# A change to a kernel

A Trainium2 kernel in Tile for eight cores. Each change is traced through the code before it is run; then its result is given, and at the end why.

## The inputs

From the reference program:

~~~python
D_MODEL = 1024
BATCH = 1
SEQ = 512
DEPTH = 1
N_META = 16
CONV_DIM = 512
CONV_WIDTH = 31
RET_HEADS = 4
RET_DK = 128
RET_DV = 256
RET_CHUNK = 128
ROPE_BASE = 10000.0
PEER_HEADS = 8
PEER_NKEYS = 128
PEER_NEXPERTS = PEER_NKEYS * PEER_NKEYS
PEER_DKEY = 256
PEER_TOPK = 16
PEER_BLOCK = 256
EPS = 1e-6
QK_W = RET_HEADS * RET_DK
V_W = RET_HEADS * RET_DV
IN_COLS = 2 * CONV_DIM + 2 * QK_W + 2 * V_W + 2 * D_MODEL
SPLIT_POINTS = (
    CONV_DIM,
    2 * CONV_DIM,
    2 * CONV_DIM + QK_W,
    2 * CONV_DIM + 2 * QK_W,
    2 * CONV_DIM + 2 * QK_W + V_W,
    2 * CONV_DIM + 2 * QK_W + 2 * V_W,
    2 * CONV_DIM + 2 * QK_W + 2 * V_W + D_MODEL,
)
kernel_name = "hybrid_conv_retention_peer_block"
_drawn_inputs = setup_float32
def setup_float32(seed: int = 0) -> dict:
    key = jax.random.key(0)
    ks = jax.random.split(key, 20)
    f32 = jnp.float32
    nrm = lambda k, shape, s: jax.random.normal(k, shape, f32) * s
    return {
        "x": nrm(ks[0], (BATCH, SEQ, D_MODEL), 1.0),
        "meta_tokens": nrm(ks[1], (N_META, D_MODEL), 1.0),
        "norm_mix_g": 1.0 + nrm(ks[2], (DEPTH, D_MODEL), 0.01),
        "w_in": nrm(ks[3], (DEPTH, D_MODEL, IN_COLS), D_MODEL ** -0.5),
        "conv_dw_w": nrm(ks[4], (DEPTH, CONV_WIDTH, CONV_DIM), CONV_WIDTH ** -0.5),
        "conv_dw_b": nrm(ks[5], (DEPTH, CONV_DIM), 0.01),
        "conv_ln_g": 1.0 + nrm(ks[6], (DEPTH, CONV_DIM), 0.01),
        "conv_ln_b": nrm(ks[7], (DEPTH, CONV_DIM), 0.01),
        "conv_proj_w": nrm(ks[8], (DEPTH, CONV_DIM, D_MODEL), CONV_DIM ** -0.5),
        "ret_proj_w": nrm(ks[9], (DEPTH, V_W, D_MODEL), V_W ** -0.5),
        "w_out": nrm(ks[10], (DEPTH, D_MODEL, D_MODEL), D_MODEL ** -0.5),
        "norm_ffn_g": 1.0 + nrm(ks[11], (DEPTH, D_MODEL), 0.01),
        "peer_w_q": nrm(ks[12], (DEPTH, D_MODEL, PEER_HEADS * PEER_DKEY), D_MODEL ** -0.5),
        "peer_sub_keys": nrm(ks[13], (DEPTH, PEER_HEADS, 2, PEER_NKEYS, PEER_DKEY // 2), (PEER_DKEY // 2) ** -0.5),
        "peer_u": nrm(ks[14], (DEPTH, PEER_NEXPERTS, D_MODEL), D_MODEL ** -0.5),
        "peer_v": nrm(ks[15], (DEPTH, PEER_NEXPERTS, D_MODEL), 0.5),
        "norm_final_g": 1.0 + nrm(ks[16], (D_MODEL,), 0.01),
    }
def setup_float32(seed=0):
    import zlib
    import numpy as np
    out = dict(_drawn_inputs(seed))
    spreads = {}
    factors = {'conv_dw_b': 7.789,
     'conv_ln_g': 53.616,
     'conv_ln_b': 56.031,
     'norm_final_g': 187.903,
     'norm_mix_g': 8.53,
     'norm_ffn_g': 21.161}
    for name, (base, spread) in spreads.items():
        noise = np.random.default_rng([zlib.crc32(name.encode()), seed]).standard_normal(out[name].shape)
        drawn = base * np.exp(spread * noise) if base else spread * noise
        out[name] = __import__('jax').numpy.asarray(drawn.astype(out[name].dtype))
    for name, factor in factors.items():
        out[name] = (out[name] * factor).astype(out[name].dtype)
    return out
def setup_inputs():
    return {k: jnp.asarray(v).astype(jnp.bfloat16) for k, v in setup_float32(0).items()}
~~~

## The kernel

This version passes the check below. Parts that the changes do not touch are left out, as marked.

~~~python
import numpy as np
import ml_dtypes
from concourse import bass, mybir
F32 = mybir.dt.float32
F16 = mybir.dt.float16
BF = mybir.dt.bfloat16
U16 = mybir.dt.uint16
AF = mybir.ActivationFunctionType
OP = mybir.AluOpType
AX = mybir.AxisListType
EIGHT = ("core_a", "core_b", "hbm")
G8 = [list(range(8))]
EPS = 1e-6
NEG = -3.0e38
ET = mybir.EngineType
BLOCKS = [(0, 1, 16), (1, 2, 8), (2, 4, 5), (4, 8, 3), (8, 16, 1)]
NC_ = sum((b - a) * n for a, b, n in BLOCKS)
def input_shard_spec():
    return {
        "conv_dw_w": (None, None, EIGHT),
        "conv_dw_b": (None, EIGHT),
        "peer_w_q": (None, None, EIGHT),
        "peer_sub_keys": (None, EIGHT, None, None, None),
        "peer_u": (None, EIGHT, None),
        "peer_v": (None, EIGHT, None),
    }
def _consts():
    half = 64
    freqs = (10000.0 ** (-np.arange(half, dtype=np.float32) / half)).astype(np.float32)
    ang = np.arange(528, dtype=np.float32)[None, :] * np.concatenate([freqs, freqs])[:, None]
    cos, sin = np.cos(ang), np.sin(ang)
    sin[:64] *= -1.0
    iota = np.tile(np.arange(128, dtype=np.float32), (128, 1))
    ident = np.eye(128, dtype=np.float32)
    perm = np.roll(np.eye(128, dtype=np.float32), 64, axis=1)
    idst = np.tile(np.eye(64, dtype=np.float32), (2, 1))
    sel = np.zeros((128, 3, 240), np.float32)
    for q in range(3):
        for k in range(16):
            sel[q * 16 + k, q, 112 + k] = 1.0
    ca = np.concatenate([cos, sin, perm, idst], axis=1).astype(np.float16)
    cb = np.concatenate([iota, sel.reshape(128, 720)], axis=1).astype(np.float16)
    p, f = np.arange(128)[:, None], np.arange(528)[None, :]
    ms = []
    for h in range(4):
        lg = np.log(1.0 - 2.0 ** (-5.0 - h))
        ms.append(np.where(f >= p, np.exp(lg * np.maximum(f - p, 0)), 0.0) * 128 ** -0.5)
    return ca, cb, np.concatenate(ms, 0).astype(ml_dtypes.bfloat16), ident
def kernel(tc, ins, outs):
    nc = tc.nc
    out = outs[0]
    V, S, P, T, SY = nc.vector, nc.scalar, nc.gpsimd, nc.tensor, nc.sync
    x, meta = ins["x"], ins["meta_tokens"]
    ca_np, cb_np, ms_np, id_np = _consts()
    ca_d = nc.inline_tensor(ca_np, "ca")
    cb_d = nc.inline_tensor(cb_np, "cb")
    ms_d = nc.inline_tensor(ms_np, "retmask")
    idb_d = nc.inline_tensor(id_np.astype(ml_dtypes.bfloat16), "identb")
    idh_d = nc.inline_tensor(id_np.astype(np.float16), "identh")
    with tc.sbuf_pool(name="sb", bufs=1) as sb, tc.psum_pool(name="ps", bufs=8) as pp:
        def bank(shape, dt=F32, name="bank"):
            return pp.tile(shape, dt, name=name, tag="bank")
        def t2k(shape, dt, name):
            return sb.tile(shape, dt, name=name, tag="t2", bufs=5)
        def t1k(shape, dt, name):
            return sb.tile(shape, dt, name=name, tag="t1", bufs=8)
        turn = [0]
        sent = []
        NOSYNC = mybir.DependencyInfo(mybir.DependencyClass.NoSync, mybir.DependencyReason.DATA)
        def xchg(dst, src, **kw):
            red = "reduce" in kw
            turn[0] += 1
            with tc.collective(replica_groups=G8, shared_outs=[dst], shared_ins=[src] if red else [], sems=1, stream=turn[0] % 4) as cc:
                (recv,) = cc.sems
                n = cc.remote_dma_broadcast_einops(dst, src, remote_sem=recv, **kw)
                if sent:
                    tc.add_manual_dep(cc.last_trigger.ins, sent[-1].ins.name, NOSYNC, reason="send in turn")
                sent.append(cc.last_trigger)
                cc.wait_inc(recv, n, acquire=[dst], acquire_for_writing=[src] if red else [])
        pid = SY.partition_id()
        SYNC = mybir.DependencyInfo(mybir.DependencyClass.Sync, mybir.DependencyReason.DATA)
        def after(a, b):
            tc.add_manual_dep(a.ins, b.ins.name, SYNC, reason="pace the loads")
        paced = []
        def pload(dst, src, gate=None, ahead=3):
            d = SY.dma_start(out=dst, in_=src)
            if gate is not None:
                after(d, gate)
            if len(paced) >= ahead:
                after(d, paced[-ahead])
            paced.append(d)
        man = tc.manual_schedule(engines={ET.PE, ET.SP, ET.Activation, ET.DVE})
        man.__enter__()
        eps = sb.tile([128, 1], F32, name="eps")
        V.memset(eps[:], EPS)
        junk = sb.tile([128, 1], F32, name="junk")
        def table(f):
            S.activation(junk[:], eps[:], f)
        table(AF.Sqrt)
        wrm = sb.tile([128, 512], BF, name="wrm", tag="t1", bufs=8)
        V.memset(wrm[:], 0.0)
        def warm(n):
            pw = bank([128, 512])
            for _ in range(n):
                T.matmul(pw[:], lhsT=wrm[:, 0:128], rhs=wrm[:], start=True, stop=True)
        xall = sb.tile([128, 5, 1024], BF, name="xall", tag="T16a")
        xsq = sb.tile([128, 5, 1024], BF, name="xsq", tag="T16b")
        XO = [1, 2, 3, 4, 0]
        for i in XO:
            n = 16 if i == 0 else 128
            SY.dma_start(out=xall[:n, i, :], in_=meta[:, :] if i == 0 else x[0, (i - 1) * 128 : i * 128, :])
        idh = sb.tile([128, 128], F16, name="idh")
        S.dma_start(out=idh[:], in_=idh_d[:, :])
        idb = sb.tile([128, 128], BF, name="idb")
        S.dma_start(out=idb[:], in_=idb_d[:, :])
        ca = sb.tile([128, ca_np.shape[1]], F16, name="ca")
        cosT, sinT, perm, idst = [ca[:, a:b] for a, b in ((0, 528), (528, 1056), (1056, 1184), (1184, 1248))]
        cb = sb.tile([128, cb_np.shape[1]], F16, name="cb")
        iota = cb[:, 0:128]
        sel = cb[0:48, 128:848].rearrange("p (q c) -> p q c", q=3)
        mhalf = sb.tile([128, 1], F32, name="mhalf")
        V.memset(mhalf[:], -0.5)
        vr1 = sb.tile([8, 128], BF, name="vr1")
        S.dma_start(out=vr1[:], in_=ins["norm_mix_g"][0, :].rearrange("(k p) -> k p", p=128))
        cwr = sb.tile([16, 128], BF, name="cwr")
        V.memset(cwr[:], 0.0)
        cw = ins["conv_dw_w"][0]
        P.dma_start(out=cwr[:, 0:64], in_=cw[0:31:2, :])
        P.dma_start(out=cwr[0:15, 64:128], in_=cw[1:31:2, :])
        vr64 = sb.tile([17, 64], BF, name="vr64")
        P.dma_start(out=vr64[0:8], in_=ins["conv_ln_g"][0, :].rearrange("(k p) -> k p", p=64))
        P.dma_start(out=vr64[8:16], in_=ins["conv_ln_b"][0, :].rearrange("(k p) -> k p", p=64))
        P.dma_start(out=vr64[16:17], in_=ins["conv_dw_b"][0, :].rearrange("(k p) -> k p", p=64))
        vr2 = sb.tile([16, 128], BF, name="vr2")
        P.dma_start(out=vr2[0:8], in_=ins["norm_ffn_g"][0, :].rearrange("(k p) -> k p", p=128))
        P.dma_start(out=vr2[8:16], in_=ins["norm_final_g"][:].rearrange("(k p) -> k p", p=128))
        def vflip(src, k, p, name, dt=BF):
            t = sb.tile([p, k], dt, name=name)
            pt = bank([p, k], BF)
            T.transpose(pt[:], src, idb[:k, :k])
            V.tensor_copy(t[:], pt[:])
            return t
        def ones(k, m, v, dt, name):
            t = sb.tile([k, m], dt, name=name)
            V.memset(t[:], v)
            return t
        o512h = ones(64, 64, 1.0 / 512, F16, "o512h")
        o512c = ones(64, 1, 1.0 / 512, BF, "o512c")
        o1c = ones(128, 1, 1.0, BF, "o1c")
        o1f = ones(64, 128, 1.0, F32, "o1f")
        o1b = ones(128, 128, 1.0, BF, "o1b")
        eps64 = ones(128, 1, EPS / 64, F32, "eps64")
        hp = sb.tile([128, 544], F16, name="hp")
        V.memset(hp[:], 0.0)
        def isqrt(dst, src, scale, bias):
            S.activation(dst, src, AF.Sqrt, scale=scale, bias=bias)
            V.reciprocal(dst, dst)
        w_in = ins["w_in"][0].rearrange("(k p) n -> p k n", p=128)
        wg = sb.tile([128, 8, 896], BF, name="wg", tag="T16d")
        cols = [
# ... lines 161 to 168 left out
        uT = sb.tile([128, 8, 16, 128], BF, name="uT")
        ud = ins["peer_u"][0].rearrange("(a p) d -> p a d", p=128)
        urs = {}
        def uload(a, gate=None):
            if a % 4 == 0:
                big = a == 8
                urs[a // 4] = sb.tile([128, 4, 1024], BF, name="ur", tag="T16d" if big else "E8", bufs=1 if big else 2)
            pload(urs[a // 4][:, a % 4, :], ud[:, a, :], gate=gate)
        done = [0]
        def utrans():
            a = done[0]
            done[0] += 1
            pt = bank([128, 8, 128], BF)
            for k in range(8):
                T.transpose(pt[:, k, :], urs[a // 4][:, a % 4, k * 128 : (k + 1) * 128], idb[:])
            return a, pt
        def uevac(a, pt, e=None):
            (e or (V.tensor_copy if a % 2 == 0 else S.copy))(uT[:, :, a, :], pt[:])
        def ufill(n, e=None):
            for _ in range(n):
                uevac(*utrans(), e)
        for j, (o, sl, n) in enumerate(cols):
            SY.dma_start(out=wg[:, :, o : o + n], in_=w_in[:, :, sl])
            if j == 3:
                SY.dma_start(out=ca[:], in_=ca_d[:, :])
        rmask = sb.tile([128, 528], BF, name="rmask")
        SY.dma_start(out=rmask[:], in_=ms_d[bass.ds((pid // 2) * 128, 128), :])
        xo = t2k([64, 1024], BF, "xo")
        SY.dma_start(out=xo[:], in_=x[0, bass.ds(pid * 64, 64), :])
        kr = t2k([128, 2, 128], BF, "kr")
        SY.dma_start(out=kr[:], in_=ins["peer_sub_keys"][0, 0].rearrange("q k d -> k q d"))
        xnT = sb.tile([128, 8, 528], F16, name="xnT", tag="X8", bufs=1)
        rss = {}
        def xstat(i):
            n = 16 if i == 0 else 128
            ss = sb.tile([128, 1], F32, name="ss", tag="ss", bufs=5)
            if i == 1:
                V.scalar_tensor_tensor(xsq[:n, i, :], xall[:n, i, :], 1.0, xall[:n, i, :], OP.mult, OP.mult, accum_out=ss[:n])
            else:
                S.activation(xsq[:n, i, :], xall[:n, i, :], AF.Square, accum_out=ss[:n])
            rs = sb.tile([128, 1], F32, name="rs", tag="rs", bufs=5)
            S.activation(rs[:n], ss[:n], AF.Sqrt, scale=1.0 / 1024, bias=eps[:n])
            rss[i] = rs
        for i in XO[:4]:
            xstat(i)
        drs = {}
        def xdiag(i):
            n = 16 if i == 0 else 128
            drs[i] = sb.tile([128, 128], F16, name="dr", tag="dr", bufs=3)
            V.reciprocal(rss[i][:n], rss[i][:n])
            (V if i in (1, 2) else P).tensor_scalar(drs[i][:n, :n], idh[:n, :n], rss[i][:n], None, OP.mult)
        def xmm(i):
            n = 16 if i == 0 else 128
            pts = [bank([128, 4, 128]) for _ in range(2)]
            for kk in range(8):
                T.matmul(pts[kk // 4][:, kk % 4, :n], lhsT=xall[:n, i, kk * 128 : (kk + 1) * 128], rhs=drs[i][:n, :n], start=True, stop=True)
            return pts
        def xev(i, pts, hf):
            n = 16 if i == 0 else 128
            o = 0 if i == 0 else 16 + (i - 1) * 128
            pt = pts[hf]
            if i in (3, 4) and hf == 1:
                for k in range(4):
                    kk = 4 * hf + k
                    S.activation(xnT[:, kk, o : o + n], pt[:, k, :n], AF.Copy, scale=g1f[:, kk : kk + 1])
            else:
                V.tensor_tensor(xnT[:, 4 * hf : 4 * hf + 4, o : o + n], pt[:, :, :n], g1T[:, 4 * hf : 4 * hf + 4].unsqueeze(2).to_broadcast([128, 4, n]), OP.mult)
        warm(9)
        xdiag(XO[0])
        g1T = vflip(vr1[:], 8, 128, "g1T")
        g1f = sb.tile([128, 8], F32, name="g1f")
        V.tensor_copy(g1f[:], g1T[:])
        zka = []
        def zk_half(h):
            if h == 0:
                zka.append(bank([128, 512]))
            for k in range(8):
                T.matmul(zka[0][:, 256 * h : 256 * h + 256], lhsT=wg[:, k, 256:384], rhs=xnT[:, k, 16 + 256 * h : 272 + 256 * h], start=(k == 0), stop=(k == 7))
        x1 = xmm(1)
        warm(2)
        xdiag(2)
        x2 = xmm(2)
        warm(1)
        xev(1, x1, 0)
        xev(1, x1, 1)
        xdiag(3)
        x3 = xmm(3)
        warm(1)
        xev(2, x2, 0)
        xev(2, x2, 1)
        xdiag(4)
        x4 = xmm(4)
        zk_half(0)
        xev(3, x3, 0)
        xev(3, x3, 1)
        xev(4, x4, 0)
        xev(4, x4, 1)
        dg = t2k([128, 16, 64], F16, "dg")
        cbf = sb.tile([64, 1], F32, name="cbf")
        cp = sb.tile([64, 8, 1024], BF, name="cp", tag="T16a")
        cpd = ins["conv_proj_w"][0].rearrange("(r p) n -> p r n", p=64)
        rp = sb.tile([128, 8, 1024], BF, name="rp", tag="T16b")
        rpd = ins["ret_proj_w"][0].rearrange("(r p) n -> p r n", p=128)
        wo = sb.tile([128, 8, 1024], BF, name="wo", tag="T16c")
        wod = ins["w_out"][0].rearrange("(r p) n -> p r n", p=128)
        wq = sb.tile([128, 8, 256], BF, name="wq")
        wqd = ins["peer_w_q"][0].rearrange("(k p) n -> p k n", p=128)
        for c in range(4):
            pload(rp[:, 2 * c : 2 * c + 2, :], rpd[:, 2 * c : 2 * c + 2, :])
# ... lines 278 to 286 left out
        kT = sb.tile([128, 2, 128], BF, name="kT")
        xoT = sb.tile([128, 8, 64], BF, name="xoT")
        def zT(o, lo=16, hi=528, mid=None):
            a = bank([128, hi - lo])
            for k in range(8):
                T.matmul(a[:], lhsT=wg[:, k, o : o + 128], rhs=xnT[:, k, lo:hi], start=(k == 0), stop=(k == 7))
                if k == 3 and mid is not None:
                    mid()
            return a
        def rot(zz):
            dst = t1k([128, 528], F16, "rotd")
            t1 = t1k([128, 528], F16, "rtmp1")
            t2 = t1k([128, 528], F16, "rtmp2")
            def piece(a, b):
                V.tensor_tensor(t2[:, a:b], zz[:, a:b], cosT[:, a:b], OP.mult)
                sw = bank([128, 512])
                T.matmul(sw[:, : b - a], lhsT=perm, rhs=zz[:, a:b], start=True, stop=True)
                V.tensor_tensor(t1[:, a:b], sw[:, : b - a], sinT[:, a:b], OP.mult)
                V.tensor_tensor(dst[:, a:b], t1[:, a:b], t2[:, a:b], OP.add)
            return dst, piece
        xstat(XO[4])
        zk_half(1)
        zk = t1k([128, 528], F16, "zz")
        S.copy(zk[:, 16:528], zka[0][:])
        table(AF.Tanh)
        wT = vflip(cwr[:], 16, 128, "wT")
        v64 = vflip(vr64[:], 17, 64, "v64")
        lgT, lbT = v64[:, 0:8], v64[:, 8:16]
        V.tensor_copy(cbf[:], v64[:, 16:17])
        v2 = vflip(vr2[:], 16, 128, "v2")
        g2T, gfT = v2[:, 0:8], v2[:, 8:16]
        xdiag(0)
        V.scalar_tensor_tensor(dg[:], idst.unsqueeze(1).to_broadcast([128, 16, 64]), 0.5, wT[:].unsqueeze(2).to_broadcast([128, 16, 64]), OP.mult, OP.mult)
        za = zT(0)
        tb = t1k([64, 528], F16, "tb")
        S.activation(tb[:, 16:528], za[64:128, :], AF.Tanh, scale=0.5)
        x0 = xmm(0)
        kr_, krot = rot(zk)
        krot(16, 528)
        xev(0, x0, 0)
        xev(0, x0, 1)
        zqp = zT(128)
        zkb = zT(256, 0, 16)
        zb = zT(0, 0, 16)
        zq = t1k([128, 528], F16, "zz")
        S.copy(zq[:, 16:528], zqp[:])
        S.copy(zk[:, 0:16], zkb[:])
        S.activation(tb[:, 0:16], zb[64:128, :], AF.Tanh, scale=0.5)
        V.scalar_tensor_tensor(hp[0:64, 30:542], tb[:, 16:528], 1.0, za[0:64, :], OP.add, OP.mult)
        jt = [(0, 16)] + [(16 + 128 * m, 128) for m in range(4)]
        vv = sb.tile([128, 5, 128], BF, name="vv")
        def vproj(i):
            j0, n = jt[i]
            pv = bank([128, 128])
            for k in range(8):
                T.matmul(pv[:n, :], lhsT=xnT[:, k, j0 : j0 + n], rhs=wg[:, k, 384:512], start=(k == 0), stop=(k == 7))
            S.copy(vv[:n, i, :], pv[:n, :])
        vproj(0)
        vproj(1)
        qr_, qrot = rot(zq)
        qrot(16, 528)
        krot(0, 16)
        V.scalar_tensor_tensor(hp[0:64, 14:30], tb[:, 0:16], 1.0, zb[0:64, :], OP.add, OP.mult)
        for i in range(2, 5):
            vproj(i)
        sc = sb.tile([128, 5, 512], BF, name="sc", tag="E5", bufs=1)
        for i in (1, 2, 3, 4, 0):
            j0, n = jt[i]
            lo = 0 if i == 0 else 128 * (i - 1)
            w = 512 - lo
            ps = bank([128, 512])
            T.matmul(ps[:n, :w], lhsT=kr_[:, j0 : j0 + n], rhs=qr_[:, 16 + lo : 528], start=True, stop=True)
            mk = rmask[:n, 16:528] if i == 0 else rmask[:, 0:w]
            V.tensor_tensor(sc[:n, i, :w], ps[:n, :w], mk, OP.mult)
            if i == 1:
                V.tensor_copy(hp[64:128, 13:541], hp[0:64, 14:542])
        e8 = lambda ap: ap.rearrange("p (s t) -> p s t", s=8)
        pc = bank([64, 512])
        for j in range(16):
            T.matmul(pc[:], lhsT=dg[:, j, :], rhs=hp[:, 2 * j : 2 * j + 512], start=(j == 0), stop=(j == 15))
        cvs = t1k([64, 512], F16, "cvs")
        S.activation(cvs[:], pc[:], AF.Identity, bias=cbf[:])
        cvr = t1k([64, 8, 64], F16, "cvr")
        xchg(cvr[:], cvs[:], rearrange="R p (S t) -> S p R t", sizes={"S": 8})
        po = bank([128, 512])
        for i, (j0, n) in enumerate(jt):
            lo = 0 if i == 0 else 128 * (i - 1)
            w = 512 - lo
            T.matmul(po[:, lo:512], lhsT=vv[:n, i, :], rhs=sc[:n, i, :w], start=(i == 0), stop=(i == 4))
        os_ = t1k([128, 512], BF, "os")
        S.copy(os_[:], po[:])
        orc = t1k([128, 8, 64], BF, "orc")
        xchg(orc[:], os_[:], rearrange="R p (S t) -> S p R t", sizes={"S": 8})
        ga = zT(512)
        gs = t1k([128, 512], F16, "gs")
        S.activation(gs[:], ga[:], AF.Tanh, scale=0.5)
        sgg = t1k([128, 8, 64], BF, "sgg")
        pm = bank([64, 64])
        for r in range(8):
            T.matmul(pm[:], lhsT=o512h[:], rhs=cvr[:, r, :], start=(r == 0), stop=(r == 7))
        mean = sb.tile([64, 64], F16, name="mean")
        V.tensor_copy(mean[:], pm[:])
        xc = t1k([64, 8, 64], F16, "xc")
        bc64 = lambda ap: ap.unsqueeze(1).to_broadcast([64, 8, 64])
        V.tensor_tensor(xc[:], cvr[:], bc64(mean[:]), OP.subtract)
        V.scalar_tensor_tensor(sgg[:], e8(gs[:]), 1.0, e8(ga[:]), OP.add, OP.mult)
        grc = t1k([128, 8, 64], BF, "grc")
        xchg(grc[:], sgg[:], rearrange="R p S t -> S p R t")
        sq = t1k([64, 8, 64], BF, "sq")
        S.activation(sq[:], xc[:], AF.Square)
        xg = t2k([64, 8, 64], F32, "xg")
        V.tensor_tensor(xg[:], xc[:], lgT.unsqueeze(2).to_broadcast([64, 8, 64]), OP.mult)
        sqo = t1k([128, 8, 64], BF, "sqo")
        S.activation(sqo[:], orc[:], AF.Square)
        snd = t2k([128, 8, 2, 64], F16, "snd")
        rv = sb.tile([64, 1], F32, name="rv")
        r4 = sb.tile([64, 4], F32, name="r4")
        dv = sb.tile([64, 64], F32, name="dv")
        d4 = sb.tile([64, 4, 64], F32, name="d4", tag="t1", bufs=8)
        rso = bank([128, 4, 64])
        def lnvar():
            pv_ = bank([64, 1])
            for r in range(8):
                T.matmul(pv_[:], lhsT=sq[:, r, :], rhs=o512c[:], start=(r == 0), stop=(r == 7))
            V.tensor_scalar(rv[:], pv_[:], EPS, None, OP.add)
            P.tensor_tensor(rv[:], rv[:], mhalf[:64], OP.pow)
            V.tensor_scalar(dv[:], idh[:64, :64], rv[:], None, OP.mult)
        def rsob():
            V.tensor_tensor(d4[:], idh[:64, :64].unsqueeze(1).to_broadcast([64, 4, 64]), r4[:].unsqueeze(2).to_broadcast([64, 4, 64]), OP.mult)
            T.matmul(rso[:], lhsT=o1f[:], rhs=d4[:], start=True, stop=True)
        def gate(hf, mid):
            a = zT(640 + 128 * hf, mid=mid)
            S.activation(snd[:, :, hf, :], e8(a[:]), AF.Tanh, scale=0.5)
        gate(0, lnvar)
        pbc = bank([64, 64])
        T.matmul(pbc[:], lhsT=o1f[:, :64], rhs=dv[:], start=True, stop=True)
        pm2 = bank([64, 4])
        for h in range(4):
            for q in range(2):
                T.matmul(pm2[:, h : h + 1], lhsT=sqo[:, 2 * h + q, :], rhs=o1c[:], start=(q == 0), stop=(q == 1))
        V.tensor_scalar(r4[:], pm2[:], 1.0 / 64, 4 * EPS, OP.mult, OP.add)
        P.tensor_tensor(r4[:], r4[:], mhalf[:64].to_broadcast([64, 4]), OP.pow)
        V.tensor_tensor(xg[:], xg[:], bc64(pbc[:]), OP.mult)
        xl = t1k([64, 8, 64], F16, "xl")
        V.tensor_tensor(xl[:], xg[:], lbT.unsqueeze(2).to_broadcast([64, 8, 64]), OP.add)
        th_ = t1k([64, 8, 64], F16, "th_")
        S.activation(th_[:], xl[:], AF.Tanh, scale=0.5)
        gate(1, None)
        rsob()
        rcv = sb.tile([128, 8, 2, 64], F16, name="rcv")
        xchg(rcv[:], snd[:], rearrange="R p S q t -> S p R q t")
        og = t2k([128, 8, 64], F32, "og")
        V.tensor_tensor(og[:], orc[:], grc[:], OP.mult)
        q4 = lambda ap: ap.rearrange("p (h q) t -> p h q t", q=2)
        oa = t1k([128, 8, 64], F16, "oa")
        V.tensor_tensor(q4(oa[:]), q4(og[:]), rso[:].unsqueeze(2).to_broadcast([128, 4, 2, 64]), OP.mult)
        cva = t1k([64, 8, 64], F16, "cva")
        V.scalar_tensor_tensor(cva[:], th_[:], 1.0, xl[:], OP.add, OP.mult)
        table(AF.Sqrt)
        for a in range(8, 12):
            uload(a)
        pt = bank([128, 2, 128], BF)
        for j in range(2):
            T.transpose(pt[:, j, :], kr[:, j, :], idb[:])
        S.copy(kT[:], pt[:])
        pt = bank([128, 8, 64], BF)
        for k in range(8):
            T.transpose(pt[:, k, :], xo[:, k * 128 : (k + 1) * 128], idb[:64, :64])
        S.copy(xoT[:], pt[:])
        m1 = t2k([128, 8, 64], F32, "m1")
        m2 = t2k([128, 8, 64], F32, "m2")
        mg = t1k([128, 8, 64], F16, "mg")
        as8 = lambda ap: ap.rearrange("p (r q) t -> p r q t", q=2)
        prt = bank([128, 8, 64])
        def rproj(m0, m1_):
            for m in range(m0, m1_):
                for r in range(8):
                    T.matmul(prt[:, m, :], lhsT=rp[:, r, m * 128 : (m + 1) * 128], rhs=oa[:, r, :], start=(r == 0), stop=(r == 7))
        rproj(0, 8)
        V.scalar_tensor_tensor(as8(m2[:]), rcv[:, 4:8], 1.0, as8(prt[:]), OP.add, OP.mult)
        pcv = [bank([128, 4, 64]) for _ in range(2)]
        for m in range(8):
            for r in range(8):
                T.matmul(pcv[m // 4][:, m % 4, :], lhsT=cp[:, r, m * 128 : (m + 1) * 128], rhs=cva[:, r, :], start=(r == 0), stop=(r == 7))
        for hf in range(2):
            sl = slice(4 * hf, 4 * hf + 4)
            V.scalar_tensor_tensor(as8(m1[:, sl]), rcv[:, 2 * hf : 2 + 2 * hf], 1.0, as8(pcv[hf][:]), OP.add, OP.mult)
            V.scalar_tensor_tensor(mg[:, sl], m1[:, sl], 0.5, m2[:, sl], OP.mult, OP.add)
        h2 = sb.tile([128, 8, 64], F32, name="h2")
        hg = t1k([128, 8, 64], F16, "hg")
        s2 = t1k([128, 8, 64], BF, "s2")
        xa = sb.tile([128, 8, 8, 64], F16, name="xa", tag="X8", bufs=1)
        ufill(2, S.copy)
        phs = [bank([128, 4, 64]) for _ in range(2)]
        for m in range(8):
            for r in range(8):
                T.matmul(phs[m // 4][:, m % 4, :], lhsT=wo[:, r, m * 128 : (m + 1) * 128], rhs=mg[:, r, :], start=(r == 0), stop=(r == 7))
        for hf in range(2):
            sl = slice(4 * hf, 4 * hf + 4)
            V.scalar_tensor_tensor(h2[:, sl], phs[hf][:], 0.5, xoT[:, sl], OP.mult, OP.add)
            V.scalar_tensor_tensor(hg[:, sl], h2[:, sl], 0.125, g2T[:, sl].unsqueeze(2).to_broadcast([128, 4, 64]), OP.mult, OP.mult)
            S.activation(s2[:, sl], h2[:, sl], AF.Square)
            xchg(xa[:, :, sl, :], hg[:, sl], repeat="R p m t -> S p R m t")
        ufill(1, V.tensor_copy)
# ... lines 491 to 493 left out
        r2 = sb.tile([128, 64], F32, name="r2")
        S.activation(r2[:], pr2[:], AF.Sqrt, scale=1.0 / 65536, bias=eps64[:])
        r2h = sb.tile([128, 64], F16, name="r2h")
        V.reciprocal(r2[:], r2[:])
        V.tensor_copy(r2h[:], r2[:])
        r2b = t1k([128, 8, 64], F16, "r2b")
        xchg(r2b[:], r2h[:], repeat="R p t -> S p R t")
        table(AF.Gelu_apprx_tanh)
        ufill(11 - done[0])
        for a in range(12, 16):
            uload(a, sent[-1])
        pload(cb[:], cb_d[:, :])
        vt = sb.tile([128, 16, 1024], BF, name="vt")
        vd = ins["peer_v"][0].rearrange("(a p) d -> p a d", p=128)
        for a in range(8):
            pload(vt[:, 2 * a : 2 * a + 2, :], vd[:, 2 * a : 2 * a + 2, :], gate=None)
        qT = sb.tile([128, 2, 4, 8, 16], F16, name="qT", tag="t2", bufs=5)
        for p in range(2):
            pq = bank([128, 8, 64])
            for k in range(8):
                T.matmul(pq[:], lhsT=wq[:, k, p * 128 : (p + 1) * 128], rhs=xa[:, :, k, :], start=(k == 0), stop=(k == 7))
            for k in range(4) if p else ():
                V.tensor_tensor(xa[:, :, k, :], xa[:, :, k, :], r2b[:], OP.mult)
            grj = lambda ap: ap.rearrange("p r (g j) -> p r g j", g=4)
            V.tensor_tensor(qT[:, p].rearrange("p g r j -> p r g j"), grj(pq[:]), grj(r2b[:]), OP.mult)
        for k in range(4, 8):
            V.tensor_tensor(xa[:, :, k, :], xa[:, :, k, :], r2b[:], OP.mult)
        ufill(1, S.copy)
        ss_ = sb.tile([128, 4, 2, 128], F32, name="skeys", tag="E5", bufs=1)
        for g in range(4):
            pS = bank([128, 2, 128])
            for p in range(2):
                T.matmul(pS[:, p, :], lhsT=qT[:, p, g].rearrange("p r j -> p (r j)"), rhs=kT[:, p, :], start=True, stop=True)
            S.copy(ss_[:, g], pS[:])
        ufill(2, S.copy)
        pe = sb.tile([128, 16, 8, 64], F16, name="pe", tag="T16c")
        an = [0]
        def act(n):
            for _ in range(n):
                a = an[0]
                an[0] += 1
                pa = bank([128, 8, 64])
                for k in range(8):
                    T.matmul(pa[:], lhsT=uT[:, k, a, :], rhs=xa[:, :, k, :], start=(k == 0), stop=(k == 7))
                S.activation(pe[:, a], pa[:], AF.Gelu_apprx_tanh)
                if done[0] < 16:
                    ufill(1, S.copy)
        def tk(shape, dt, name, bufs=2):
            return sb.tile(shape, dt, name=name, tag="tk_" + name, bufs=bufs)
        iota54 = iota[:, 0:NC_]
        t16s, idxs, c16s, eids, mks, vals = {}, {}, {}, {}, {}, {}
        def top16(vals_, idx_, srcs, tmp):
            n = range(len(srcs))
            for j in n:
                V.max(vals_[j][:, 0:8], srcs[j])
            for j in n:
                V.max_index(idx_[j][:, 0:8], vals_[j][:, 0:8], srcs[j])
            for j in n:
                V.match_replace(tmp[j], vals_[j][:, 0:8], srcs[j], NEG)
            for j in n:
                V.max(vals_[j][:, 8:16], tmp[j])
            for j in n:
                V.max_index(idx_[j][:, 8:16], vals_[j][:, 8:16], tmp[j])
        scr = sb.tile([128, 4096], F32, name="scr", tag="T16b")
        GP = [(j, p) for j in range(2) for p in range(2)]
        def keymax(th):
# ... lines 560 to 565 left out
            ia = tk([128, 2, 16], F32, "ia")
            P.tensor_scalar(ia[:], idx[:, :, 0, :], 128.0, None, OP.mult)
            eid = scr[:, 3072 + 256 * th : 3072 + 256 * th + 2 * NC_].rearrange("p (j n) -> p j n", j=2)
            o = 0
            for a, b, n in BLOCKS:
                r = b - a
                sh = [128, 2, r, n]
                P.tensor_tensor(eid[:, :, o : o + r * n].rearrange("p j (r n) -> p j r n", r=r), ia[:, :, a:b].unsqueeze(3).to_broadcast(sh), idx[:, :, 1, 0:n].unsqueeze(2).to_broadcast(sh), OP.add)
                o += r * n
            t16s[th], eids[th] = t16, eid
        def candmax(th):
# ... lines 577 to 579 left out
            for a, b, n in BLOCKS:
                r = b - a
                sh = [128, 2, r, n]
                V.tensor_tensor(cand[:, :, o : o + r * n].rearrange("p j (r n) -> p j r n", r=r), t16[:, :, 0, a:b].unsqueeze(3).to_broadcast(sh), t16[:, :, 1, 0:n].unsqueeze(2).to_broadcast(sh), OP.add)
                o += r * n
            c16 = tk([128, 2, 16], F32, "c16")
# ... lines 586 to 589 left out
            pf = tk([128, 32, 2], F16, "pf")
            V.tensor_copy(pf[:], p16[:].rearrange("p j k -> p (j k)").unsqueeze(2).to_broadcast([128, 32, 2]))
            mk = tk([128, 32, NC_], F16, "mk", 1)
            h = NC_ // 2
            v4 = lambda ap: ap.rearrange("p k (i j) -> p k i j", j=2)
            V.tensor_tensor(v4(mk[:]), v4(iota54.unsqueeze(1).to_broadcast([128, 32, NC_])), pf[:].unsqueeze(2).to_broadcast([128, 32, h, 2]), OP.is_equal)
            mk2 = scr[:, 0 : 32 * NC_].rearrange("p (j k n) -> p j k n", j=2, k=16)
            for j in range(2):
                P.tensor_tensor(mk2[:, j], mk[:, 16 * j : 16 * j + 16, :], eids[th][:, j].unsqueeze(1).to_broadcast([128, 16, NC_]), OP.mult)
            mks[th] = mk2
        exs = {}
        def expo(th):
            c16 = c16s[th]
            ng = tk([128, 2], F32, "ng")
            V.tensor_scalar(ng[:], c16[:, :, 0], -1.0, None, OP.mult)
            ex = tk([128, 2, 16], F32, "ex")
            zs = tk([128, 2], F32, "zs")
            for j in range(2):
                S.activation(ex[:, j], c16[:, j], AF.Exp, bias=ng[:, j : j + 1], accum_out=zs[:, j : j + 1])
            exs[th] = (ex, zs)
        def decode(th):
# ... lines 611 to 623 left out
        wrb = sb.tile([128, 2, 8, 16, 32], F16, name="wrb", tag="T16a")
        def sendhk(th):
            pt = bank([48, 2, 128], F16)
            hv = tk([48, 8, 32], F16, "hv")
            for j in range(2):
                T.transpose(pt[:, j, :], vals[th][:, j].rearrange("p q k -> p (q k)"), idh[:])
            V.tensor_copy(hv[:].rearrange("p s (j t) -> p s j t", j=2), pt[:].rearrange("p j (s t) -> p s j t", s=8))
            hr = tk([48, 8, 32], F16, "hr")
            xchg(hr[:], hv[:], rearrange="R p S t -> S p R t")
            hrs[th] = hr
        def spread(th):
            hk = bank([128, 3, 32])
            for q in range(3):
                for h in range(8):
                    T.matmul(hk[:, q, :], lhsT=sel[:, q, 112 - 16 * h : 240 - 16 * h], rhs=hrs[th][:, h, :], start=(h == 0), stop=(h == 7))
            h_ = tk([128, 3, 32, 2], F16, "hsd")
            V.tensor_copy(h_[:], hk[:].unsqueeze(3).to_broadcast([128, 3, 32, 2]))
            hsd[th] = h_
        def hot(th, t0, t1, stages=(0, 1, 2)):
            sh = [128, 16, 64, 2]
            if 0 in stages:
                ABs[th, t0] = sb.tile([128, 2, 16, 128], F16, name="AB", tag="E8", bufs=2)
# ... lines 646 to 648 left out
            A, B = v(ABs[th, t0][:, 0]), v(ABs[th, t0][:, 1])
# ... lines 650 to 657 left out
        def wmm(th, b0, b1):
            if b0 == 0:
                wss[th] = sb.tile([128, 8, 16, 32], F16, name="ws", tag="T16d")
# ... lines 661 to 670 left out
        def pmul(th, a0, a1):
            sl = pe[:, a0:a1, :, 32 * th : 32 * th + 32]
            V.tensor_tensor(sl, sl, wr[th][:, :, a0:a1, :].rearrange("p r a t -> p a r t"), OP.mult)
# ... lines 674 to 707 left out
        GR = [(0, 32), (32, 16), (48, 16)]
        ts = lambda g: slice(GR[g][0], GR[g][0] + GR[g][1])
        rrs, prs, pys, yas = {}, {}, {}, {}
        def vcols(g, c0, c1, d0, d1):
            n = GR[g][1]
            if d0 == c0:
                prs[g, c0] = sb.tile([128, c1 - c0, 8, n], BF, name="pr", tag="t2", bufs=5)
# ... lines 715 to 719 left out
            if d1 == c1:
# ... lines 721 to 729 left out
                else:
                    rr = sb.tile([128, c1 - c0, n], BF, name="rr", tag="rr", bufs=5)
                    xchg(rr[:], prs[g, c0][:], reduce="R p m S t -> S p m t", op=OP.add)
                    rrs[g, c0] = rr[:]
        def addres(g, c0, c1):
            V.tensor_tensor(h3[:, c0:c1, ts(g)], h2[:, c0:c1, ts(g)], rrs[g, c0], OP.add)
            S.activation(s3[:, c0:c1, ts(g)], h3[:, c0:c1, ts(g)], AF.Square)
            V.tensor_tensor(hq[:, c0:c1, ts(g)], h3[:, c0:c1, ts(g)], gfT[:, c0:c1].unsqueeze(2).to_broadcast([128, c1 - c0, GR[g][1]]), OP.mult)
        def fold(g, c0, c1):
            n = GR[g][1]
            if c0 == 0:
                pys[g] = [bank([n, 4, 128], BF), bank([n, 4, 128], BF), bank([n, 1])]
            for m in range(c0, c1):
                T.matmul(pys[g][2][:], lhsT=s3[:, m, ts(g)], rhs=o1c[:], start=(m == 0), stop=(m == 7))
                T.transpose(pys[g][m // 4][:, m % 4, :], hq[:, m, ts(g)], idb[:])
        def finish(g):
            t0, n = GR[g]
            r3 = tk([32, 1], F32, "r3")
            isqrt(r3[:n], pys[g][2][:], 1.0 / 1024, eps[:n])
            yo = sb.tile([n, 8, 128], BF, name="yo", tag="t2", bufs=5)
            V.tensor_scalar(yo[:, 0:4], pys[g][0][:], r3[:n], None, OP.mult)
            S.activation(yo[:, 4:8], pys[g][1][:], AF.Copy, scale=r3[:n])
            ya = sb.tile([n, 8, 1024], BF, name="ya", tag="T16a" if g == 1 else "T16b")
            xchg(ya[:], yo[:].rearrange("p m d -> p (m d)"), repeat="R p d -> S p R d")
            yas[g] = ya[:]
            if g != 1:
                SY.dma_start(out=out[0].rearrange("(r t) d -> t r d", t=64)[t0 : t0 + n], in_=ya[:])
# ... lines 757 to 789 left out
~~~

## The check

Each version is built for the chip and then run in the instruction-level simulator with its race detector on. The run must end, and the outputs must be finite and agree with the reference within bounds. A version can fail by a data race, a semaphore race, a deadlock, NaN or inf, wrong values, a read of memory that it has not written, or a refusal by the build. The simulator fills memory that was never written with NaN and refuses most reads of bytes that still belong to an earlier tile. Tile gives a tile its slot at its first write; tiles of one tag take their slots in the order in which the code first writes them, while other ready work may be reordered; a deadlock over slots is found when the kernel is built.

## Change 1, to the kernel above

~~~diff
--- before.py
+++ after.py
@@ -106,13 +106,15 @@
         xall = sb.tile([128, 5, 1024], BF, name="xall", tag="T16a")
         xsq = sb.tile([128, 5, 1024], BF, name="xsq", tag="T16b")
         XO = [1, 2, 3, 4, 0]
+        vr1 = sb.tile([8, 128], BF, name="vr1")
+        SY.dma_start(out=vr1[:], in_=ins["norm_mix_g"][0, :].rearrange("(k p) -> k p", p=128))
         for i in XO:
             n = 16 if i == 0 else 128
             SY.dma_start(out=xall[:n, i, :], in_=meta[:, :] if i == 0 else x[0, (i - 1) * 128 : i * 128, :])
+        idb = sb.tile([128, 128], BF, name="idb")
+        S.dma_start(out=idb[:], in_=idb_d[:, :])
         idh = sb.tile([128, 128], F16, name="idh")
         S.dma_start(out=idh[:], in_=idh_d[:, :])
-        idb = sb.tile([128, 128], BF, name="idb")
-        S.dma_start(out=idb[:], in_=idb_d[:, :])
         ca = sb.tile([128, ca_np.shape[1]], F16, name="ca")
         cosT, sinT, perm, idst = [ca[:, a:b] for a, b in ((0, 528), (528, 1056), (1056, 1184), (1184, 1248))]
         cb = sb.tile([128, cb_np.shape[1]], F16, name="cb")
@@ -120,8 +122,6 @@
         sel = cb[0:48, 128:848].rearrange("p (q c) -> p q c", q=3)
         mhalf = sb.tile([128, 1], F32, name="mhalf")
         V.memset(mhalf[:], -0.5)
-        vr1 = sb.tile([8, 128], BF, name="vr1")
-        S.dma_start(out=vr1[:], in_=ins["norm_mix_g"][0, :].rearrange("(k p) -> k p", p=128))
         cwr = sb.tile([16, 128], BF, name="cwr")
         V.memset(cwr[:], 0.0)
         cw = ins["conv_dw_w"][0]
@@ -198,46 +198,27 @@
         kr = t2k([128, 2, 128], BF, "kr")
         SY.dma_start(out=kr[:], in_=ins["peer_sub_keys"][0, 0].rearrange("q k d -> k q d"))
         xnT = sb.tile([128, 8, 528], F16, name="xnT", tag="X8", bufs=1)
-        rss = {}
-        def xstat(i):
+        ss5 = sb.tile([128, 5], F32, name="ss5")
+        V.memset(ss5[:], 1.0)
+        for i in XO:
             n = 16 if i == 0 else 128
-            ss = sb.tile([128, 1], F32, name="ss", tag="ss", bufs=5)
-            if i == 1:
-                V.scalar_tensor_tensor(xsq[:n, i, :], xall[:n, i, :], 1.0, xall[:n, i, :], OP.mult, OP.mult, accum_out=ss[:n])
-            else:
-                S.activation(xsq[:n, i, :], xall[:n, i, :], AF.Square, accum_out=ss[:n])
-            rs = sb.tile([128, 1], F32, name="rs", tag="rs", bufs=5)
-            S.activation(rs[:n], ss[:n], AF.Sqrt, scale=1.0 / 1024, bias=eps[:n])
-            rss[i] = rs
-        for i in XO[:4]:
-            xstat(i)
-        drs = {}
-        def xdiag(i):
-            n = 16 if i == 0 else 128
-            drs[i] = sb.tile([128, 128], F16, name="dr", tag="dr", bufs=3)
-            V.reciprocal(rss[i][:n], rss[i][:n])
-            (V if i in (1, 2) else P).tensor_scalar(drs[i][:n, :n], idh[:n, :n], rss[i][:n], None, OP.mult)
+            S.activation(xsq[:n, i, :], xall[:n, i, :], AF.Square, accum_out=ss5[:n, i : i + 1])
+        rs5 = sb.tile([128, 5], F32, name="rs5")
+        S.activation(rs5[:], ss5[:], AF.Sqrt, scale=1.0 / 65536, bias=eps64[:])
+        r16 = t2k([128, 528], F16, "r16")
+        o1h = ones(128, 128, 1.0, F16, "o1h")
         def xmm(i):
             n = 16 if i == 0 else 128
-            pts = [bank([128, 4, 128]) for _ in range(2)]
-            for kk in range(8):
-                T.matmul(pts[kk // 4][:, kk % 4, :n], lhsT=xall[:n, i, kk * 128 : (kk + 1) * 128], rhs=drs[i][:n, :n], start=True, stop=True)
-            return pts
-        def xev(i, pts, hf):
+            pt = bank([128, 8, 128], BF)
+            for k in range(8):
+                T.transpose(pt[:, k, :n], xall[:n, i, k * 128 : (k + 1) * 128], idb[:n, :n])
+            return pt
+        def xev(i, pt):
             n = 16 if i == 0 else 128
             o = 0 if i == 0 else 16 + (i - 1) * 128
-            pt = pts[hf]
-            if i in (3, 4) and hf == 1:
-                for k in range(4):
-                    kk = 4 * hf + k
-                    S.activation(xnT[:, kk, o : o + n], pt[:, k, :n], AF.Copy, scale=g1f[:, kk : kk + 1])
-            else:
-                V.tensor_tensor(xnT[:, 4 * hf : 4 * hf + 4, o : o + n], pt[:, :, :n], g1T[:, 4 * hf : 4 * hf + 4].unsqueeze(2).to_broadcast([128, 4, n]), OP.mult)
-        warm(9)
-        xdiag(XO[0])
+            V.scalar_tensor_tensor(xnT[:, :, o : o + n], pt[:, :, :n], 0.125, g1T[:].unsqueeze(2).to_broadcast([128, 8, n]), OP.mult, OP.mult)
+        warm(5)
         g1T = vflip(vr1[:], 8, 128, "g1T")
-        g1f = sb.tile([128, 8], F32, name="g1f")
-        V.tensor_copy(g1f[:], g1T[:])
         zka = []
         def zk_half(h):
             if h == 0:
@@ -245,24 +226,28 @@
             for k in range(8):
                 T.matmul(zka[0][:, 256 * h : 256 * h + 256], lhsT=wg[:, k, 256:384], rhs=xnT[:, k, 16 + 256 * h : 272 + 256 * h], start=(k == 0), stop=(k == 7))
         x1 = xmm(1)
-        warm(2)
-        xdiag(2)
+        warm(1)
+        xev(1, x1)
         x2 = xmm(2)
         warm(1)
-        xev(1, x1, 0)
-        xev(1, x1, 1)
-        xdiag(3)
+        xev(2, x2)
         x3 = xmm(3)
         warm(1)
-        xev(2, x2, 0)
-        xev(2, x2, 1)
-        xdiag(4)
+        xev(3, x3)
         x4 = xmm(4)
+        x0 = xmm(0)
+        warm(1)
         zk_half(0)
-        xev(3, x3, 0)
-        xev(3, x3, 1)
-        xev(4, x4, 0)
-        xev(4, x4, 1)
+        xev(4, x4)
+        xev(0, x0)
+        V.reciprocal(rs5[:], rs5[:])
+        prr = [bank([128, 512]), bank([128, 16])]
+        def rbc(i):
+            n = 16 if i == 0 else 128
+            dr = sb.tile([128, 128], F16, name="dr", tag="dr", bufs=3)
+            V.tensor_scalar(dr[:n, :n], idh[:n, :n], rs5[:n, i : i + 1], None, OP.mult)
+            dst = prr[1][:] if i == 0 else prr[0][:, (i - 1) * 128 : i * 128]
+            T.matmul(dst, lhsT=o1h[:n, :], rhs=dr[:n, :n], start=True, stop=True)
         dg = t2k([128, 16, 64], F16, "dg")
         cbf = sb.tile([64, 1], F32, name="cbf")
         cp = sb.tile([64, 8, 1024], BF, name="cp", tag="T16a")
@@ -304,35 +289,39 @@
                 V.tensor_tensor(t1[:, a:b], sw[:, : b - a], sinT[:, a:b], OP.mult)
                 V.tensor_tensor(dst[:, a:b], t1[:, a:b], t2[:, a:b], OP.add)
             return dst, piece
-        xstat(XO[4])
+        table(AF.Tanh)
         zk_half(1)
+        for i in XO:
+            rbc(i)
         zk = t1k([128, 528], F16, "zz")
         S.copy(zk[:, 16:528], zka[0][:])
-        table(AF.Tanh)
+        S.copy(r16[:, 16:528], prr[0][:])
+        S.copy(r16[:, 0:16], prr[1][:])
         wT = vflip(cwr[:], 16, 128, "wT")
         v64 = vflip(vr64[:], 17, 64, "v64")
         lgT, lbT = v64[:, 0:8], v64[:, 8:16]
         V.tensor_copy(cbf[:], v64[:, 16:17])
         v2 = vflip(vr2[:], 16, 128, "v2")
         g2T, gfT = v2[:, 0:8], v2[:, 8:16]
-        xdiag(0)
-        V.scalar_tensor_tensor(dg[:], idst.unsqueeze(1).to_broadcast([128, 16, 64]), 0.5, wT[:].unsqueeze(2).to_broadcast([128, 16, 64]), OP.mult, OP.mult)
+        V.tensor_tensor(cosT, cosT, r16[:], OP.mult)
+        V.tensor_tensor(sinT, sinT, r16[:], OP.mult)
         za = zT(0)
-        tb = t1k([64, 528], F16, "tb")
-        S.activation(tb[:, 16:528], za[64:128, :], AF.Tanh, scale=0.5)
-        x0 = xmm(0)
         kr_, krot = rot(zk)
         krot(16, 528)
-        xev(0, x0, 0)
-        xev(0, x0, 1)
+        zar = t2k([128, 528], F16, "zar")
+        V.tensor_tensor(zar[:, 16:528], za[:], r16[:, 16:528], OP.mult)
+        tb = t1k([64, 528], F16, "tb")
+        S.activation(tb[:, 16:528], zar[64:128, 16:528], AF.Tanh, scale=0.5)
+        V.scalar_tensor_tensor(dg[:], idst.unsqueeze(1).to_broadcast([128, 16, 64]), 0.5, wT[:].unsqueeze(2).to_broadcast([128, 16, 64]), OP.mult, OP.mult)
         zqp = zT(128)
         zkb = zT(256, 0, 16)
         zb = zT(0, 0, 16)
         zq = t1k([128, 528], F16, "zz")
         S.copy(zq[:, 16:528], zqp[:])
         S.copy(zk[:, 0:16], zkb[:])
-        S.activation(tb[:, 0:16], zb[64:128, :], AF.Tanh, scale=0.5)
-        V.scalar_tensor_tensor(hp[0:64, 30:542], tb[:, 16:528], 1.0, za[0:64, :], OP.add, OP.mult)
+        V.tensor_tensor(zar[:, 0:16], zb[:], r16[:, 0:16], OP.mult)
+        S.activation(tb[:, 0:16], zar[64:128, 0:16], AF.Tanh, scale=0.5)
+        V.scalar_tensor_tensor(hp[0:64, 30:542], tb[:, 16:528], 1.0, zar[0:64, 16:528], OP.add, OP.mult)
         jt = [(0, 16)] + [(16 + 128 * m, 128) for m in range(4)]
         vv = sb.tile([128, 5, 128], BF, name="vv")
         def vproj(i):
@@ -340,13 +329,13 @@
             pv = bank([128, 128])
             for k in range(8):
                 T.matmul(pv[:n, :], lhsT=xnT[:, k, j0 : j0 + n], rhs=wg[:, k, 384:512], start=(k == 0), stop=(k == 7))
-            S.copy(vv[:n, i, :], pv[:n, :])
+            S.activation(vv[:n, i, :], pv[:n, :], AF.Copy, scale=rs5[:n, i : i + 1])
         vproj(0)
         vproj(1)
         qr_, qrot = rot(zq)
         qrot(16, 528)
         krot(0, 16)
-        V.scalar_tensor_tensor(hp[0:64, 14:30], tb[:, 0:16], 1.0, zb[0:64, :], OP.add, OP.mult)
+        V.scalar_tensor_tensor(hp[0:64, 14:30], tb[:, 0:16], 1.0, zar[0:64, 0:16], OP.add, OP.mult)
         for i in range(2, 5):
             vproj(i)
         sc = sb.tile([128, 5, 512], BF, name="sc", tag="E5", bufs=1)
@@ -379,7 +368,9 @@
         xchg(orc[:], os_[:], rearrange="R p (S t) -> S p R t", sizes={"S": 8})
         ga = zT(512)
         gs = t1k([128, 512], F16, "gs")
-        S.activation(gs[:], ga[:], AF.Tanh, scale=0.5)
+        gar = t1k([128, 512], F16, "gar")
+        V.tensor_tensor(gar[:], ga[:], r16[:, 16:528], OP.mult)
+        S.activation(gs[:], gar[:], AF.Tanh, scale=0.5)
         sgg = t1k([128, 8, 64], BF, "sgg")
         pm = bank([64, 64])
         for r in range(8):
@@ -389,7 +380,7 @@
         xc = t1k([64, 8, 64], F16, "xc")
         bc64 = lambda ap: ap.unsqueeze(1).to_broadcast([64, 8, 64])
         V.tensor_tensor(xc[:], cvr[:], bc64(mean[:]), OP.subtract)
-        V.scalar_tensor_tensor(sgg[:], e8(gs[:]), 1.0, e8(ga[:]), OP.add, OP.mult)
+        V.scalar_tensor_tensor(sgg[:], e8(gs[:]), 1.0, e8(gar[:]), OP.add, OP.mult)
         grc = t1k([128, 8, 64], BF, "grc")
         xchg(grc[:], sgg[:], rearrange="R p S t -> S p R t")
         sq = t1k([64, 8, 64], BF, "sq")
@@ -416,7 +407,9 @@
             T.matmul(rso[:], lhsT=o1f[:], rhs=d4[:], start=True, stop=True)
         def gate(hf, mid):
             a = zT(640 + 128 * hf, mid=mid)
-            S.activation(snd[:, :, hf, :], e8(a[:]), AF.Tanh, scale=0.5)
+            zg = t1k([128, 512], F16, "zg")
+            V.tensor_tensor(zg[:], a[:], r16[:, 16:528], OP.mult)
+            S.activation(snd[:, :, hf, :], e8(zg[:]), AF.Tanh, scale=0.5)
         gate(0, lnvar)
         pbc = bank([64, 64])
         T.matmul(pbc[:], lhsT=o1f[:, :64], rhs=dv[:], start=True, stop=True)
~~~

### Trace

1. The hunks in order.
   - Loads: `vr1` moves to the SY queue ahead of `xall`; `idb` is loaded before `idh`.
   - Statistics: the `ss`/`rs` rings, `xdiag` and `g1f` go. `ss5`, `rs5` (both [128,5] F32), `r16` (tag t2) and `o1h` come. `xmm` becomes eight bf16 transposes into one bank, and `xev` one `scalar_tensor_tensor`.
   - Prologue: new warm counts, `xmm(0)` earlier, `prr` (two banks), `rbc` with tag `dr`.
   - Middle: `table(AF.Tanh)` earlier, `r16` evacuated, `cosT`/`sinT` scaled in place, `zar` (t2) replaces `za`/`zb` reads, and `dg` is written later.
   - `vproj` gets a `scale`; `gar` and `zg` (t1) replace PSUM reads of `ga` and the gates.

2. Loads. `vflip(vr1[:], 8, 128, "g1T")` reads `vr1` and `idb`; both are written by DMAs earlier in the code. `idh` is first read in `rbc`, after its DMA. The names keep their shapes, so this closes.

3. Statistics. Does any lane hold NaN? `V.memset(ss5[:], 1.0)` fills all 128x5. The trips i=1..4 overwrite columns 1..4 on 128 partitions; i=0 overwrites column 0 on 16. The whole-tile `Sqrt` therefore reads 1.0 in column 0, partitions 16..127. `eps64` is made above by `ones(128, 1, EPS / 64, ...)`. The accumulator output overwrote a never-written `ss` in the passing code, so the 1.0 is not added in.

4. Is the scaling consistent? sqrt(ss/65536 + EPS/64) = sqrt((ss/1024 + EPS)/64) = rms/8. After `V.reciprocal(rs5[:], rs5[:])`, `rs5` is 8/rms. `xev` stores 0.125·x·g in `xnT`. The product is x·g/rms, as before. With g near 8.53, `xnT` is near 1 in F16 and r near 8, far from overflow.

5. Transposes. `bank([128, 8, 128], BF)` is 2048 bytes, one bank. For n=128 every run is 256 bytes. For n=16, `pt[:, k, :16]` starts at 256k bytes with an even run of 16. The Trainium skill (PSUM page) states that 2-byte transposes write pairs as one word and that elements land properly when runs are even and word-aligned; both hold. Nothing accumulates in that bank. `xev` has one PSUM input, read at bf16, and writes F16 to SBUF: legal. For i=0 it reads only `[:, :, :16]`, which was written.

6. `xnT` columns: i=1 writes 16..143, i=2 144..271, i=4 400..527, i=0 0..15. `zk_half(0)` reads 16..271, written by `xev(1)` and `xev(2)`, both earlier in the code. `zk_half(1)` reads 272..527, after `xev(4)`. Its `start=True` clears only bits of the bank, while the first half is complete and stays as data.

7. `rbc`: trip i=1 writes `dr[:128,:128]` = identity·`rs5[:,1]`; the matmul with ones gives rs of each token in all 128 partitions, columns 0..127 of `prr[0]`. Trip 3 (i=3) writes columns 256..383. The last trip, i=0, uses 16 rows into `prr[1]`. Tag `dr` has three slots: the fourth `dr` waits for the first `rbc` matmul, which waits only on `zk_half(1)` and earlier `xev`s. No cycle. `S.copy` then fills `r16[:, 16:528]` and `[0:16]`, all 528 columns.

8. Does every consumer of `xnT` get r exactly once?
   - k and q: `zk`/`zq` are copied unscaled, and `rot` multiplies by `cosT` and `sinT`, now times `r16`. `perm` permutes partitions and leaves columns alone, so r of the same token applies. `zkb` joins before `krot(0, 16)`, with columns 0..15 also scaled.
   - conv: `zar` = `za`·r and `zb`·r feed both tanh and product.
   - v: rows are tokens, and `scale=rs5[:n, i : i + 1]` matches `jt[i]`.
   - gates: `gar` and `zg` are multiplied by `r16[:, 16:528]`.
   All printed uses are covered, none twice. `cosT` and `sinT` have no other printed reader. `perm` and `idst` occupy other columns of `ca` and stay untouched.

9. Operands. `tb` reads `zar[64:128]` on ScalarE. The vector products take `tb` and `zar[0:64]`, or `gs` and `gar`, both inputs starting at partition 0. `AF.Copy` with a [P,1] scale appeared in the removed code. Legal.

10. Tag t2, five slots. First writes run `xo`, `kr`, `r16`, `zar`, `dg`: all five. `xg` is the sixth. Can it start? `zar` was last read by the `hp[0:64, 14:30]` write and `dg` by the sixteen conv matmuls; both precede `xg` and need nothing from it. `snd` takes the other. `og` needs one more: `r16` is last read by `zg` in `gate(1)`, `xg` by the `xl` write, both before `og` on VectorE. `m2` and `m1` follow the `xo` and `kr` transposes. Slots come from a free pool, so old `xo` does not block `xg`. Sizes: 1056 bytes for `zar` and `r16` fit a 2048-byte slot.

11. Tag t1, eight slots. At the q rotation `zk`, k's three tiles, `tb`, `zq`, then q's two temporaries make nine. Does that stick? q's `t2` is the seventh and `t1` the eighth; `dst` is the ninth, but `zq`'s last readers (the `t2` product and the `sw` matmul) precede it. Eight remain, so it closes. Later: `cvs`, `cvr`, `os_`, `orc`, `gar`, `gs`, `xc`, `sgg` fill eight; `grc` is the ninth. By then `cvr` is finished after `xc`, and `gs` and `gar` after `sgg`. At `zg` of `gate(0)`, `orc`, `grc`, `sq` and `sqo` remain; at `gate(1)`, `orc`, `grc`, `xl`, `th_`. Room remains in both, with `d4` following.

12. PSUM tag of eight. Around `zk_half(1)`: `zka`, `prr` (two) and the `vflip` banks. `zka` and `prr` are evacuated by ScalarE copies that wait only on earlier matmuls. Then `za`, `sw`, `zqp`, `zkb`, `zb` make five. No shortage.

13. Engine order. ScalarE: squares, `Sqrt`, Tanh table, `zk` and `r16` copies, `tb`, `zq`. VectorE: `dr`s, three `vflip` copies, `cosT`, `sinT`, k rotation, `zar`, `dg`. PE: `rbc`, `vflip`s, `za`, `sw`, `zqp`. `tb` waits on `zar`, which waits on `za` and on the rotation, which waits on the `zk` copy already issued. No wait points backward. The Sqrt now needs all five tiles before Tanh is loaded, and nothing Sqrt-based follows until the later `table(AF.Sqrt)`.

14. Space: `ss` and `rs` rings (five padded 32-byte slots each, 320) and `g1f` (32) leave; `ss5`, `rs5` (64) and `o1h` (256) arrive: 352 against 320, no growth. `xall` and `xsq` are finished with earlier than before, so `cp` and `rp` do not wait longer on a cycle.

15. Parts left out (_consts is printed; candmax, decode, hot, keymax, vcols, wmm are partly hidden) do not visibly touch the changed names; lines 278 to 286 are not shown. No fault followed from the steps. The riskiest new access is `r16` held in t2 through `gate(1)`, closed by the releases of `zar` and `dg` before `xg` and `snd`. The forecast is a pass.

Verdict before the run: it passes the check (chance of passing: 87 in 100).

### Result

The version passed the check.

## Why change 1 passed

A near version deadlocked:

~~~text
concourse.bass_interp.DeadlockException: Deadlock detected!
Tile tb_360 (needed by I-361, InstActivation from kernel.py::316) is waiting for a slot of tag 't1' of pool 'sb' (bufs=8); all of that tag's slots are held by cosR_337, r16_178, rotd_350, rtmp1_351, rtmp2_352, sinR_339, zar_358, zz_320.
Tile ur_632 (needed by I-633, InstDMACopy from kernel.py::86) is waiting for a slot of tag 'T16d' of pool 'sb' (bufs=1); all of that tag's slots are held by wg_152.
If the tiles on a line above must be live at the same time, raise bufs= for their tag or give some of them another tag.
[cut]
~~~

From that version to this one:

~~~diff
--- before.py
+++ after.py
@@ -206,5 +206,5 @@
         rs5 = sb.tile([128, 5], F32, name="rs5")
         S.activation(rs5[:], ss5[:], AF.Sqrt, scale=1.0 / 65536, bias=eps64[:])
-        r16 = t1k([128, 528], F16, "r16")
+        r16 = t2k([128, 528], F16, "r16")
         o1h = ones(128, 128, 1.0, F16, "o1h")
         def xmm(i):
@@ -284,8 +284,8 @@
             t2 = t1k([128, 528], F16, "rtmp2")
             def piece(a, b):
-                V.tensor_tensor(t2[:, a:b], zz[:, a:b], cosR[:, a:b], OP.mult)
+                V.tensor_tensor(t2[:, a:b], zz[:, a:b], cosT[:, a:b], OP.mult)
                 sw = bank([128, 512])
                 T.matmul(sw[:, : b - a], lhsT=perm, rhs=zz[:, a:b], start=True, stop=True)
-                V.tensor_tensor(t1[:, a:b], sw[:, : b - a], sinR[:, a:b], OP.mult)
+                V.tensor_tensor(t1[:, a:b], sw[:, : b - a], sinT[:, a:b], OP.mult)
                 V.tensor_tensor(dst[:, a:b], t1[:, a:b], t2[:, a:b], OP.add)
             return dst, piece
@@ -304,12 +304,10 @@
         v2 = vflip(vr2[:], 16, 128, "v2")
         g2T, gfT = v2[:, 0:8], v2[:, 8:16]
-        cosR = t1k([128, 528], F16, "cosR")
-        V.tensor_tensor(cosR[:], cosT, r16[:], OP.mult)
-        sinR = t1k([128, 528], F16, "sinR")
-        V.tensor_tensor(sinR[:], sinT, r16[:], OP.mult)
+        V.tensor_tensor(cosT, cosT, r16[:], OP.mult)
+        V.tensor_tensor(sinT, sinT, r16[:], OP.mult)
         za = zT(0)
         kr_, krot = rot(zk)
         krot(16, 528)
-        zar = t1k([128, 528], F16, "zar")
+        zar = t2k([128, 528], F16, "zar")
         V.tensor_tensor(zar[:, 16:528], za[:], r16[:, 16:528], OP.mult)
         tb = t1k([64, 528], F16, "tb")
~~~

The place most easily broken is the eight-slot `t1` ring around the key rotation. In the near version, `r16`, `cosR`, `sinR` and `zar` also lived there. Its message lists them with `zz`, `rotd`, `rtmp1` and `rtmp2` as the eight holders while `tb` waits.

None of the eight could be released first. `krot(0, 16)` still needs `cosR`, `sinR`, `zz` and the three rotation tiles. The `hp` write needs `zar` together with `tb`. The later gates need `r16`. All of those come after `tb` in the code. The `ur` line is likely a consequence: `wg` still has readers beyond the stuck point.

Here `V.tensor_tensor(cosT, cosT, r16[:], OP.mult)` and its `sinT` twin scale in place, and `r16` and `zar` are `t2k` tiles. Four tiles then hold `t1`, and `tb` is the fifth.

The five `t2` slots are filled exactly by `xo`, `kr`, `r16`, `zar` and `dg`. `xg` and `snd` can follow because the last reads of `zar` (`hp[0:64, 14:30]`) and `dg` (the convolution) come earlier. `r16` is last read in `gate(1)`, before `og`.

The deciding rule, that a tile needs a free slot of its tag at its first write, is in the text of the check, and the message shows it applied.

On a chip. No chip run of this version is shown, and a pass in the simulator leaves that open.

The trace in hindsight. The forecast was right. Steps 10 and 11 decided it, by counting `t2` and `t1`.

Step 11 is false in "then q's two temporaries make nine": `zk` 1, k's tiles 3, `tb` 1, `zq` 1 and two temporaries make eight. Only q's `rotd` is the ninth, and it can take the slot of `zq`, as the step goes on to say. The step is also false in counting `sq` among the tiles that remain at `zg` of `gate(0)`: `lnvar`, the last reader of `sq`, is called inside `zT` before `zg` is written. That leaves one more slot free and changes nothing.

Step 7 is false in "which waits only on `zk_half(1)` and earlier `xev`s": the first `rbc` matmul also reads its own `dr`, a VectorE product of `idh` and `rs5`. That adds no cycle.

The pass settles that the slots suffice and, for the simulator, that the left-out lines 278 to 286, which step 15 could not read, bring no fault to this change.

To carry over. When a change adds tiles to a shared tag, count at each first write the earlier tiles of that tag that still have a later reader or writer in the code, including a rotation tile whose second piece comes later.
